# A change to a kernel

A Trainium2 kernel in raw Bass. Each change is traced through the code before it is run; then its result is given, and at the end why.

## The inputs

From the reference program:

~~~python
D_MODEL = 1024
BATCH = 1
SEQ = 256
DEPTH = 2
DEC_BATCH = 8
DEC_SEQ = 8
PAST_LEN = 1024
PAGE_SIZE = 128
N_MIXERS = 2
N_GDN_LAYERS = (DEPTH + 1) // 2
N_NSA_LAYERS = DEPTH // 2
RMS_EPS = 1e-6
GDN_QK_HEADS = 8
GDN_V_HEADS = 16
GDN_DK = 128
GDN_DV = 128
GDN_QK_DIM = GDN_QK_HEADS * GDN_DK
GDN_V_DIM = GDN_V_HEADS * GDN_DV
GDN_CONV_CH = 2 * GDN_QK_DIM + GDN_V_DIM
GDN_CONV_W = 4
GDN_CHUNK = 64
GDN_PROJ = GDN_CONV_CH + GDN_V_DIM + 2 * GDN_V_HEADS
NSA_HEADS = 16
NSA_KV_GROUPS = 4
NSA_GROUP_SIZE = NSA_HEADS // NSA_KV_GROUPS
NSA_DH = 64
NSA_Q_DIM = NSA_HEADS * NSA_DH
NSA_KV_DIM = NSA_KV_GROUPS * NSA_DH
NSA_N_KV = 6
NSA_N_GATES = 3
NSA_PROJ = NSA_Q_DIM + NSA_N_KV * NSA_KV_DIM + NSA_N_GATES * NSA_HEADS
CMP_STRIDE = 16
CMP_LEN = 2 * CMP_STRIDE
CMP_HIDDEN = 256
SEL_BLOCK = 64
SEL_TOPN = 8
WINDOW = 512
NSA_Q_BLOCK = 64
NEG_INF = -1e30
FORCE_SCORE = 1e9
D_FF = 2816
FFN_CONV_W = 3
kernel_name = "hybrid_gdn_nsa_convffn_step"
~~~

The reference program's inputs, by name, type and shape:

~~~text
x_prompt: float32 [1, 256, 1024]
x_sample: float32 [8, 8, 1024]
cache_nsa_kv: float32 [1, 80, 128, 4, 4, 64]
cache_nsa_win: float32 [1, 8, 512, 2, 4, 64]
state_gdn_s: float32 [1, 8, 16, 128, 128]
state_gdn_conv: float32 [1, 8, 3, 4096]
state_ffn_conv: float32 [2, 8, 2, 2816]
page_table: int32 [8, 8]
gdn_norm: float32 [1, 1024]
gdn_w_in: float32 [1, 1024, 6176]
gdn_conv_w: float32 [1, 4, 4096]
gdn_a_log: float32 [1, 16]
gdn_dt_bias: float32 [1, 16]
gdn_out_norm: float32 [1, 128]
gdn_w_out: float32 [1, 2048, 1024]
nsa_norm: float32 [1, 1024]
nsa_w_in: float32 [1, 1024, 2608]
nsa_cmp_pe: float32 [1, 2, 32, 64]
nsa_cmp_w1: float32 [1, 2, 32, 64, 256]
nsa_cmp_w2: float32 [1, 2, 256, 64]
nsa_w_out: float32 [1, 1024, 1024]
ffn_norm: float32 [2, 1024]
ffn_w_up: float32 [2, 1024, 5632]
ffn_conv_w: float32 [2, 3, 2816]
ffn_w_down: float32 [2, 2816, 1024]
final_norm: float32 [1024]
~~~

## The kernel

This version passes the check below. Parts that the changes do not touch are left out, as marked.

~~~python
from contextlib import ExitStack
import numpy as np
import concourse.bass as bass
from concourse import mybir
ALU = mybir.AluOpType
ACT = mybir.ActivationFunctionType
F32 = mybir.dt.float32
F32R = mybir.dt.float32r
I32 = mybir.dt.int32
AX = mybir.AxisListType
P = 128
D = 1024
KD = D // P
TP, NB, TQ = 256, 8, 8
TS = NB * TQ
T = TP + TS
# ... lines 17 to 23 left out
FF = 2816
# ... lines 25 to 27 left out
HEADS, GROUPS, DH = 16, 4, 64
REP = HEADS // GROUPS
Q_DIM = HEADS * DH
# ... lines 31 to 39 left out
PCMP = PSUB - 1
# ... lines 41 to 45 left out
RING = 4
# ... lines 47 to 135 left out
        self.sem, self.order, self.at, self.first = sem, order, 0, len(order) if lag else 1 if loop else 0
        self.index = {name: n for n, name in enumerate(order)}
        assert len(self.index) == len(order)
    def step(self, name):
        assert self.order[self.at] == name, (name, self.order[self.at])
        self.at = (self.at + 1) % len(self.order)
        return 1
    def count(self, name, it=0):
        return it * len(self.order) + self.index[name] + 1 + self.first
    def all_before(self, it, extra=0):
        return it * len(self.order) + extra + self.first
class Space:
    def __init__(self, low, high, cut, size):
        self.low, self.high, self.cut, self.size, self.at = low, high, cut, size, 0
# ... lines 150 to 164 left out
def build(nc, ins, outs, where, base_cols):
    ctx = ExitStack()
    with ctx:
        def sem(name):
            return ctx.enter_context(nc.semaphore(name))
        def steps(name, order, loop=False, lag=False):
            return Steps(sem(name), order, loop, lag)
        size, cut = 53072, 22840
# ... lines 173 to 176 left out
        psum = ctx.enter_context(nc.psum_tensor("psum", [P, 8, 512], F32))
# ... lines 178 to 248 left out
        for tb, rows in ((0, P), (1, P), (2, TS)):
# ... lines 250 to 268 left out
        S1 = dict(pe=steps("turned", [f"g{n}" for n in range(7)] + ["sum"] + [f"g{n}" for n in range(7, NTURN)]),
                  dve=steps("turned_copied_dve", ["g0", "g2", "half0", "quarter0", "tile0", "g4", "half1", "quarter1", "tile1",
                                                  "half2", "quarter2", "tile2", "g6", "inverse"] + [f"scaled{k}" for k in range(KD)]),
                  act=steps("turned_copied_act", ["g1", "square0", "g3", "square1", "g5", "square2", "root", "g7", "g8", "g9", "g10", "g11"]))
# ... lines 273 to 287 left out
            pe.matmul(psum[:, SUM_BANK, 0:T], ones, rinv, start=True, stop=True).then_inc(pe_steps.sem, pe_steps.step("sum"))
# ... lines 289 to 370 left out
                self.pe_steps = steps(f"{name}_summed", ["sum"])
# ... lines 372 to 398 left out
                pe.matmul(psum[:, SUM_BANK, 0:T], ones, rinv, start=True, stop=True).then_inc(self.pe_steps.sem, self.pe_steps.step("sum"))
            def act_root(self, act):
                act.wait_ge(self.pe_steps.sem, self.pe_steps.count("sum"))
# ... lines 402 to 437 left out
        def stream(sp, name, source, only=None):
# ... lines 439 to 494 left out
        def multiply_unit(pe, name, i, j, tile, high, low, kn, lanes=(0, 1), from_tile=None):
            w = UNITS[name][0] + j
            pe.wait_ge(lo_done, w + 4 * i + 1)
            lo, hi = ring_lo[w % RING], (hi_wide if "down" in name else hi_ring)[w % RING]
# ... lines 499 to 562 left out
        def pe_gdn_in(pe):
# ... lines 564 to 579 left out
            for half in range(2):
                for k in range(KD):
                    cols = slice(half * VH, (half + 1) * VH)
# ... lines 583 to 681 left out
        def dve_gates(dve):
# ... lines 683 to 722 left out
            turned = psum[:, 5, 0:3 * 4 * VH].rearrange("p (u c h) -> p u c h", u=3, c=4)
# ... lines 724 to 753 left out
        W3 = 3 * P
        kS = space.take(W3)
        qS = space.take(T)
        hd = []
# ... lines 758 to 765 left out
        ktok = space.take(3, P)
# ... lines 767 to 771 left out
        row_src = [hd[h]["rows"][32 * h:32 * h + VH] for h in range(2)]
        row_ones = [ones[32 * h:32 * h + VH, :] for h in range(2)]
        o_heads = qkv[:, 2 * QKH:, :]
        SMALL, LEVELS = 5, 7
        head_size = 320 + 3 * W3 + 3 * T + W3 + 2 * P + NB * P + 6 * P
        pair_of = lambda at, n: space.take(2, head_size, off=scratch + W3 + T)[:, :, at:at + n].rearrange("p h (c q j) -> p h c q j", q=4, j=32)
        at_blocks, bts_blocks = pair_of(T + W3, W3), pair_of(T + 2 * W3, W3)
        compact = [const("spare")[:, 192 * x:192 * (x + 1)] for x in range(4)]
# ... lines 780 to 786 stand in the diff
            dve=steps("core_dve", both(["bts", "d", "cd", "at1"]) + ["atc", "ya", "yb", "x0"] + both(["at2"])
# ... lines 788 to 795 stand in the diff
        w1 = space.take(2, 16, CHID, off=at)
# ... lines 797 to 800 left out
        TURNED = 2
        turned = [space.take(4 * P, off=at + x * 4 * P) for x in range(TURNED)]
        turned_low = [rounded(f"turned_low{x}", turned[x]) for x in range(TURNED)]
        at += TURNED * 4 * P
        turned_high = [rounded(f"turned_high{x}", space.take(4 * P, off=o)) for x, o in ((0, at), (1, where["spare"][0] + 768))]
# ... lines 806 to 818 left out
        cmp_out = [sem("compressed_keys_stored"), sem("compressed_values_stored")]
# ... lines 820 to 827 stand in the diff
            for v in range(2):
                sp.dma_start(w1[:, v], ins["nsa_cmp_w1"][0, v].rearrange("s d h -> (s d) h").rearrange("(c p) h -> p c h", p=P)).then_inc(w1_in, 16)
            sp.dma_start(w2_cmp, ins["nsa_cmp_w2"][0].rearrange("v (t p) d -> p (v t) d", p=P)).then_inc(w1_in, 16)
            def load_raw(g, v, x, taken=None):
                for n in range(2 * NPG):
                    page = sp.value_load(pages_sb[0:1, bass.ds(2 * NPG * g + NB * NPG * v + n, 1)], min_val=0, max_val=NPOOL - 1)
                    if n == 0 and taken is not None:
                        sp.wait_ge(C["pe"].sem, taken)
                    src = kv_sub[bass.ds(page, 1)].rearrange("o n s c -> (o n) s c")[:, 8 * x:8 * x + 8, v * KV_DIM:(v + 1) * KV_DIM]
                    sp.dma_start(raw[x][8 * n:8 * n + 8], src).then_inc(raw_in[x], 16)
            def store_pair(g, v):
                i = g + 4 * v
                for h in range(2):
# ... lines 841 to 847 stand in the diff
                    sp.dma_start(cv_dram[:, bass.ds(2 * g, 2), :], cv_stage).then_inc(cmp_out[1], 16)
            def next_raw(g, v, x, i):
                load_raw(g, v, x, taken=C["pe"].count(f"t{4 * x + 3}", i))
            def load_w1_values(m):
                sp.wait_ge(C["pe"].sem, C["pe"].count(f"u{m}", 3))
                rows = ins["nsa_cmp_w1"][0, 1].rearrange("s d h -> (s d) h").rearrange("(a c p) h -> c p a h", p=P, a=2)
                sp.dma_start(w1[:, 0].rearrange("p (a c) h -> p c a h", a=2)[:, m], rows[m]).then_inc(w1_values_in[m], 16)
            new = outs["gdn_s_sample"].rearrange("l b h k v -> (l h) k b v")
            first = outs["gdn_s_prompt"].rearrange("l b h k v -> (l b h) k v")
            for x in range(2):
                load_raw(0, 0, x)
            for v in range(2):
# ... lines 860 to 867 left out
# ... lines 868 to 874 stand in the diff
# ... lines 875 to 881 left out
        def pe_bias_columns(pe):
            pe.wait_ge(bias_act, 1)
            for t in range(2):
# ... lines 885 to 921 stand in the diff
                        for e in range(2):
                            g = 2 * x + e
                            last = pe.matmul(psum[64 * e:64 * e + DH, T_BANK, x * NC2:(x + 1) * NC2], w2_cmp[:, t, :],
                                             cmp_hid[t][:, group_at(g):group_at(g) + NC2], start=(t == 0), stop=(t == 1))
            else:
                for g in range(GROUPS):
                    for t in range(2):
                        for b in range(2):
# ... lines 930 to 1005 stand in the diff
                    pe.wait_ge(dve_steps.sem, dve_steps.count(ready, i))
                    pe.matmul(psum[0:32, bank, 4 * P - 8:4 * P], compact[1 if name == "cp" else 3][:, 0:32], ident[:, 0:8], start=True, stop=True)
                    for h, c in blocks_of:
                        for q in range(4):
# ... lines 1010 to 1021 stand in the diff
                    pe.wait_ge(dve_steps.sem, dve_steps.count(f"Y{h}" if k == SMALL else f"x{k - 1}{h}", i))
# ... lines 1023 to 1029 stand in the diff
                        pe.wait_ge(dve_steps.sem, dve_steps.count(f"p{k}{h}", i))
                        for c0, n in chunk[:2]:
                            last = pe.matmul(psum[:, A_BANK[h], c0:c0 + n], d["Y"][:, c0:c0 + P], d["P"][:, c0:c0 + n], start=True, stop=True)
                        last.then_inc(pe_steps.sem, pe_steps.step(f"x{k}{h}"))
                for h in range(2):
# ... lines 1035 to 1038 left out
                    for c0, n in chunk[:2]:
# ... lines 1040 to 1047 stand in the diff
                for u in range(3):
                    last = pe.transpose(psum[:, A_BANK[h], u * P:(u + 1) * P], hd[h]["v"][:, u * P:(u + 1) * P], ident)
# ... lines 1050 to 1056 stand in the diff
                for b in range(4):
                    for x in range(2):
                        for e in range(2):
                            last = pe.matmul(psum[64 * x + 32 * e:64 * x + 32 * e + 32, B_BANK[h], 3 * P:4 * P], kqmask[:, e, b, x, :],
                                             hd[h]["S0"][:, 4 * e + b, :], start=(b == 0), stop=(b == 3))
                last.then_inc(pe_steps.sem, pe_steps.step(f"ks{h}"))
            for h in range(2):
                d = hd[h]
                pe.wait_ge(dve_steps.sem, dve_steps.count(f"rs{h}", i))
                pe.wait_ge(act_steps.sem, act_steps.count(f"r{h}", i))
# ... lines 1067 to 1073 stand in the diff
                pe.wait_ge(act_steps.sem, act_steps.count(f"qs{h}", i))
                pe.matmul(psum[:, B_BANK[h], 0:P], d["kdec"][:, 0, :], d["vn"][:, 0, :], start=True, stop=True).then_inc(pe_steps.sem, pe_steps.step(f"s1{h}"))
            turn_rows(pe, i, 7)
            for h in range(2):
# ... lines 1078 to 1089 stand in the diff
                pe.matmul(psum[:, B_BANK[h], 3 * P:4 * P], d["kdec"][:, 1, :], d["vn"][:, 1, :], start=True, stop=True).then_inc(pe_steps.sem, pe_steps.step(f"s2{h}"))
            for h in range(2):
                d, o = hd[h], psum[:, A_BANK[h], :]
                pe.matmul(o[:, 0:P], d["vn"][:, 0, :], d["qkd"][:, 0:P], start=True, stop=True)
                pe.matmul(o[:, P:TP], d["vn"][:, 1, :], d["qkd"][:, P:TP], start=True, stop=False)
# ... lines 1095 to 1101 stand in the diff
                pe.wait_ge(act_steps.sem, act_steps.count(f"o{h}", i))
                pe.wait_ge(dve_steps.sem, dve_steps.count(f"s2{h}", i))
                for x, b in ((0, A_BANK[h]), (1, B_BANK[h])):
# ... lines 1105 to 1114 stand in the diff
            act.wait_ge(bias_pe, 1)
            act.copy(bias_rows, psum[:, 6, 0:CHID]).then_inc(bias_act, 1)
            act.wait_ge(bias_pe, 2)
            act.copy(pe_bias, psum[:, 4, 0:4]).then_inc(bias_act, 1)
# ... lines 1119 to 1155 stand in the diff
                for u in range(3):
                    r = P if u < 2 else TS
                    last = act.activation(hd[h]["R"][0:r, u, :], psum[0:r, A_BANK[h], u * P:(u + 1) * P], ACT.Copy,
                                          scale=gtok[0:r, u, C_B, bass.ds(2 * i + h, 1)])
                last.then_inc(act_steps.sem, act_steps.step(f"r{h}"))
            for h in range(2):
# ... lines 1162 to 1169 stand in the diff
            act.wait_ge(S5["pool"].sem, S5["pool"].count("kmask", i))
            for x in ("k", "q"):
# ... lines 1172 to 1178 stand in the diff
            dve_steps, pe_steps, act_steps, pool_steps = S5["dve"], S5["pe"], S5["act"], S5["pool"]
            dve.sem_inc(dve_steps.sem, dve_steps.first - 4)
            for h in range(2):
                rows_of(dve, 0, h).then_inc(dve_steps.sem, 2)
            dve.memset(kS[:, T:W3], 0.0).then_inc(pads, 1)
            for h in hd:
                for name in ("v", "at", "bts", "Y"):
                    dve.memset(h[name][:, T:W3], 0.0).then_inc(pads, 1)
# ... lines 1187 to 1190 left out
            with dve.Fori(0, QKH) as i:
                for h in range(2):
                    dve.wait_ge(pe_steps.sem, pe_steps.count(f"rows{h}", i))
                    dve.tensor_tensor(hd[h]["bts"][:, 0:T], psum[:, B_BANK[h], 0:T], const("strict3"), ALU.mult).then_inc(dve_steps.sem, dve_steps.step(f"bts{h}"))
# ... lines 1195 to 1197 left out
                        last = dve.tensor_scalar(hd[h]["dec"][:, c0:c0 + n], psum[:, A_BANK[h], c0:c0 + n], col(P, u, C_G, i, h), 0.0,
                                                 ALU.subtract, ALU.min)
# ... lines 1200 to 1202 left out
                    dve.tensor_tensor(hd[h]["dec"], hd[h]["dec"], const("causal3"), ALU.mult).then_inc(dve_steps.sem, dve_steps.step(f"cd{h}"))
# ... lines 1204 to 1206 left out
                        dve.wait_ge(pe_steps.sem, pe_steps.count("gram", i))
# ... lines 1208 to 1258 left out
                        dve.tensor_tensor(pair(hd[h]["P"][:, 0:n]), pair(psum[:, A_BANK[h], 0:n]),
                                          const(f"level{k}").unsqueeze(1).to_broadcast([P, 2, P]), ALU.mult).then_inc(dve_steps.sem, dve_steps.step(f"p{k}{h}"))
# ... lines 1261 to 1283 left out
                for h in range(2):
                    dve.wait_ge(pe_steps.sem, pe_steps.count(f"v1{h}", i))
                    dve.tensor_copy(hd[h]["vn"][:, 1, :], psum[:, B_BANK[h], 2 * P:3 * P]).then_inc(dve_steps.sem, dve_steps.step(f"vn1{h}"))
                for h in range(2):
# ... lines 1288 to 1290 left out
                    dve.scalar_tensor_tensor(out=hd[h]["S"][:, 1, :], in0=hd[h]["S"][:, 0, :], scalar=hd[h]["egc"][:, TP - 1:TP],
                                                    in1=psum[:, B_BANK[h], 3 * P:4 * P], op0=ALU.mult, op1=ALU.add).then_inc(dve_steps.sem, dve_steps.step(f"s2{h}"))
# ... lines 1293 to 1295 left out
                for h in range(2):
                    dve.wait_ge(pe_steps.sem, pe_steps.count(f"snew{h}", i))
                    dve.wait_ge(pool_steps.sem, pool_steps.count(f"s0g{h}", i))
# ... lines 1299 to 1310 stand in the diff
        def split_w1(pool, v, m):
            part = lambda ap: ap.rearrange("p (a c) h -> p c a h", a=2)[:, m]
            if v:
                pool.wait_ge(w1_values_in[m], 16)
# ... lines 1315 to 1331 stand in the diff
                last = pool.tensor_tensor(kqmask[:, :, :, x, :], four.unsqueeze(1).to_broadcast([P, 2, 4, 32]),
                                          src[:, TP:T].rearrange("p (e c) -> p e c", e=2).unsqueeze(2).to_broadcast([P, 2, 4, 32]), ALU.mult)
            last.then_inc(pool_steps.sem, pool_steps.step("kmask"))
            pool.wait_ge(state_out, STATES * i + 16)
# ... lines 1336 to 1351 stand in the diff
        SPREAD_BANKS = (4, 5, 6, 7)
        S6 = dict(pe=steps("gate_norm_pe", [f"sum{g}" for g in range(8)] + [f"wide{j}" for j in range(VH)]),
                  act=steps("gate_norm_act", [f"sq{g}" for g in range(8)] + ["root"]),
                  dve=steps("gate_norm_dve", [f"gated{g}" for g in range(4)] + ["inv"] + [f"out{j}" for j in range(VH)]))
        o_hi = rounded("gated_high", o_heads)
        o_lo = rounded("gated_low", z)
        def act_gate_norm(act):
            for g in range(8):
                if g >= 2:
                    act.wait_ge(S6["pe"].sem, S6["pe"].count(f"sum{g - 2}"))
# ... lines 1362 to 1416 left out
        def ffn_stage(l, norm, next_norm):
# ... lines 1418 to 1426 left out
            rows = space.take(FF, parts=18, off=dead)
# ... lines 1428 to 1446 left out
            def pe(eng):
                def unit(i, j, from_tile=None):
                    multiply_unit(eng, up, i, j, tile, h_high, lambda k: low_rounded[:, k, :], KD, from_tile=from_tile)
                def turn_tail(i, j, done):
# ... lines 1451 to 1453 left out
                    ins_ = eng.transpose(psum[0:nt, 4, j * P:(j + 1) * P], tails[:, j, 0:nt], ident)
# ... lines 1455 to 1568 left out
        def nsa_stages():
# ... lines 1570 to 1607 left out
            def stream_in(sp):
                w0 = UNITS["nsa_in"][0]
                w = ins["nsa_w_in"][0].rearrange("(k p) n -> p k n", p=P)
                for n in range(10):
                    sp.wait_ge(unit_done, w0 + n - RING + 1)
                    sl = slot(w0 + n)[:, 0:KD * 256]
                    if n < 4:
                        c0 = (n // 2) * 512 + (n % 2) * P
                        views = [(sl.rearrange("p (k r h d) -> p k r h d", k=KD, r=2, h=2)[:, :, r, h, :],
                                  w[:, :, c0 + 256 * h + DH * r:c0 + 256 * h + DH * (r + 1)]) for h in range(2) for r in range(2)]
                    else:
                        c0 = Q_DIM + (n - 4) * 256
# ... lines 1620 to 1637 left out
            def dve_in(dve):
                for n in range(10):
                    for l in range(2):
                        dve.wait_ge(tile_done[l], product_count("nsa_in", n // 4, n % 4, l))
                        src = bank("nsa_in", n % 4, l)[:, 0:T]
                        if n < 4:
                            ins_ = dve.scalar_tensor_tensor(out=qT[:, 2 * n + l, :], in0=src, scalar=float(DH) ** -0.5, in1=rinv, op0=ALU.mult, op1=ALU.mult)
# ... lines 1645 to 1875 left out
            X_BANK, T_BANK_K, Y_BANK, Z_BANK, P_BANK = (0, 1, 2), 3, 4, 5, (6, 7)
# ... lines 1877 to 2370 left out
            def copy(eng, kind):
                for n in range(6):
                    if n % 2 == (kind == "dve"):
                        dst, src = y[:, n // 2, 512 * (n % 2):512 * (n % 2) + 512], psum[:, Y_BANK[n], :]
                        scale = inv_rows[:, n // 2:n // 2 + 1]
                        ins_ = eng.tensor_scalar(dst, src, scale, None, ALU.mult) if kind == "dve" else eng.activation(dst, src, ACT.Copy, scale=scale)
                        ins_.then_inc(s[kind].sem, s[kind].step(f"g{n}"))
# ... lines 2378 to 2594 left out
def kernel(**inputs):
# ... lines 2596 to 2607 left out
    outs = {name: nc.dram_tensor(f"out_{name}_dram", shape, _mybir.dt.float32, kind="ExternalOutput").ap()
# ... lines 2609 to 2612 left out
~~~

## The check

Each version is built for the chip and then run in the instruction-level simulator with its race detector on. The run must end, and the outputs must be finite and agree with the reference within bounds. A version can fail by a data race, a semaphore race, a deadlock, NaN or inf, wrong values, a read of memory that it has not written, or a refusal by the build. The simulator fills memory that was never written with NaN and refuses most reads of bytes that still belong to an earlier tile.

## Change 1, to the kernel above

~~~diff
--- before.py
+++ after.py
@@ -780,7 +780,7 @@
         at_c, X_c, Y_c, P_c = (x.rearrange("p (h c j) -> p h c j", h=2, c=3) for x in compact)
         both = lambda names: [f"{x}{h}" for x in names for h in range(2)]
         S5 = dict(
-            pe=steps("core_pe", ["gram0", "ktok", "gram"] + both(["rows"])
+            pe=steps("core_pe", ["gram0", "gram"] + both(["rows"]) + ["ktok"]
                      + [f"{x}{k}" for k in range(1, SMALL) for x in ("cp", "cx")]
                      + [f"{x}{k}{h}" for k in range(SMALL, LEVELS) for x in "pxy" for h in range(2) if not (x == "x" and k == LEVELS - 1)]
                      + both(["vtok", "ks", "v0", "s1", "ks1", "v1", "s2", "o"]) + both(["snew"]), lag=True),
@@ -788,8 +788,8 @@
                       + ["cp1"] + both(["qkd"]) + ["cx1", "cy1"] + both(["qd"]) + [f"{x}{k}" for k in range(2, SMALL) for x in ("cp", "cx", "cy")]
                       + both(["X", "Y"]) + [f"{x}{k}{h}" for k in range(SMALL, LEVELS) for x in "pxy" for h in range(2) if not (x == "x" and k == LEVELS - 1)]
                       + both(["rs", "vn0", "vns", "s1", "r1", "vn1", "s2", "row"]) + both(["snew"]), lag=True),
-            act=steps("core_act", both(["v"]) + ["ktok"] + both(["egc", "dec", "kdec", "r"]) + both(["qs"]) + both(["o"]) + ["k", "q"], lag=True),
-            pool=steps("core_pool", ["lo0", "lo1", "kmask"] + [f"lo{m}" for m in range(2, 7)] + ["s0g0", "s0g1", "lo7", "spread0", "spread1"], lag=True))
+            act=steps("core_act", both(["egc", "dec"]) + ["ktok"] + both(["v", "kdec", "r"]) + both(["qs"]) + both(["o"]) + ["k", "q"], lag=True),
+            pool=steps("core_pool", ["lo1", "kmask"] + [f"lo{m}" for m in range(2, 7)] + ["s0g0", "s0g1", "lo7", "spread0", "spread1", "lo0next"], lag=True))
         NC2 = 2 * NCMP
         UNITS_CMP = NB
         at = idle_at
@@ -820,8 +820,18 @@
         raw_in = [sem("raw_first_half_in"), sem("raw_second_half_in")]
         bias_pe, bias_act = sem("pe_bias_product"), sem("pe_bias_copied")
         C = dict(
-            pe=steps("cmp_pe", ["t0", "t1", "u0"] + [x for m in range(2, 8) for x in (f"t{m}", f"u{m - 1}")] + ["h0", "u7", "o"], lag=True),
-            act=steps("cmp_act", [f"{x}{m}" for m in range(8) for x in "cr"] + ["h0", "h1", "s"], loop=True))
+            pe=steps("cmp_pe", ["t1", "u0", "o_prev", "t2", "u1"] + [x for m in range(3, 8) for x in (f"t{m}", f"u{m - 1}")] + ["t0next", "h0", "u7"], lag=True),
+            act=steps("cmp_act", ["c1", "r1", "s_prev"] + [f"{x}{m}" for m in range(2, 8) for x in "cr"] + ["c0next", "r0next", "h0", "h1"], lag=True))
+        def c_count(eng, name, u):
+            if name in ("t0", "c0", "r0"):
+                if isinstance(u, int) and u == 0:
+                    return C[eng].first - (name == "c0")
+                return C[eng].count(f"{name}next", u - 1)
+            if name in ("o", "s"):
+                return C[eng].count(f"{name}_prev", u + 1)
+            return C[eng].count(name, u)
+        def low_rows_count(m, u):
+            return S5["pool"].count("lo0next", u - 1) if m == 0 else S5["pool"].count(f"lo{m}", u)
         H_BANK, T_BANK = (5, 6), 7
         def sp_compress(sp):
             sp.wait_ge(ab_done, 1)
@@ -841,7 +851,7 @@
                     sp.wait_ge(S5["dve"].sem, S5["dve"].count(f"snew{h}", i))
                     sp.dma_start(new[bass.ds(2 * i + h, 1)].rearrange("o k b v -> (o k) b v"), hd[h]["S0"]).then_inc(state_out, 16)
                     sp.dma_start(first[bass.ds(2 * i + h, 1)].rearrange("o k v -> (o k) v"), hd[h]["S"][:, 1, :]).then_inc(state_out, 16)
-                sp.wait_ge(C["act"].sem, C["act"].count("s", i))
+                sp.wait_ge(C["act"].sem, c_count("act", "s", i))
                 if v == 0:
                     sp.dma_start(ck_dram[:, :, bass.ds(NC2 * g, NC2)], ck_stage).then_inc(cmp_out[0], 16)
                 else:
@@ -868,7 +878,7 @@
                 store_pair(3, v)
                 if v == 0:
                     next_raw(0, 1, 1, 3)
-            sp.wait_ge(C["pe"].sem, C["pe"].count("o", UNITS_CMP - 1))
+            sp.wait_ge(C["pe"].sem, c_count("pe", "o", UNITS_CMP - 1))
         bias_rows = const("spare")[:, 768:768 + CHID]
         def pe_bias_products(pe):
             pe.wait_ge(w1_in, 48)
@@ -885,37 +895,50 @@
                 for odd in range(2):
                     last = pe.matmul(psum[:, 4, t:4:2], bias_rows[:, t * P:(t + 1) * P], ident[:, 32 * odd:32 * odd + 65:64], start=(odd == 0), stop=(odd == 1))
             last.then_inc(bias_pe, 1)
-        def turn_rows(pe, u, m):
+        def turn_rows(pe, u, m, first=False):
             if m % 4 == 0:
                 pe.wait_ge(raw_in[m // 4], 256 * (u + 1))
-            pe.wait_ge(C["act"].sem, C["act"].count(f"c{m - 1}", u) if m else C["act"].all_before(u))
+            if m == 0:
+                if not first:
+                    pe.wait_ge(C["act"].sem, c_count("act", "c7", u - 1))
+            elif m == 2 and not first:
+                pe.wait_ge(C["act"].sem, c_count("act", "s", u - 1))
+            else:
+                pe.wait_ge(C["act"].sem, c_count("act", f"c{m - 1}", u))
             for j in range(4):
                 c0 = (j % 2) * P
                 last = pe.transpose(psum[:, T_BANK, j * P:(j + 1) * P], raw[m // 4][:, 2 * (m % 4) + j // 2, c0:c0 + P], ident)
-            last.then_inc(C["pe"].sem, C["pe"].step(f"t{m}"))
+            last.then_inc(C["pe"].sem, C["pe"].step(f"t{m}" if m else "t0next") if m or not first else 1)
         HIGH_FIRST = ([(t, half, part) for t in range(2) for half in range(2) for part in ("low_weights", "high_weights")]
                       + [(t, half, "low_rows") for t in range(2) for half in range(2)])
-        def hidden_part(pe, u, v, n):
+        def hidden_part(pe, u, v, n, none_follows=None):
             m, piece = n // 4, n % 4
             if piece == 0:
                 pe.wait_ge(w1_split, 8 * v + m + 1)
-                pe.wait_ge(C["act"].sem, C["act"].count(f"r{m}", u))
+                pe.wait_ge(C["act"].sem, c_count("act", f"r{m}", u))
+                if m == 0:
+                    pe.wait_ge(C["act"].sem, c_count("act", "h1", u - 1))
             for t, half, part in HIGH_FIRST[3 * piece:3 * piece + 3]:
                 if part == "low_rows" and t == 0 and half == 0:
-                    pe.wait_ge(S5["pool"].sem, S5["pool"].count(f"lo{m}", u))
+                    pe.wait_ge(S5["pool"].sem, low_rows_count(m, u))
                 weights = w1_low if part == "low_weights" else w1_high
                 rows = (turned_low if part == "low_rows" else turned_high)[m % TURNED][:, 8 * half:8 * half + 4 * NC2]
                 last = pe.matmul(psum[:, H_BANK[t], 0:4 * NC2], weights[:, 8 * half + m, t * P:(t + 1) * P], rows,
                                  start=(m == 0 and half == 0 and part == "low_weights"), stop=(m == 7 and half == 1 and part == "low_rows"))
                 if part == "low_rows" and half == 1:
                     if t == 1:
-                        last.then_inc(C["pe"].sem, C["pe"].step(f"u{m}"))
+                        done = C["pe"].step(f"u{m}")
+                        if none_follows:
+                            done += C["pe"].step(none_follows)
+                        last.then_inc(C["pe"].sem, done)
                     elif m == 7:
                         last.then_inc(C["pe"].sem, C["pe"].step("h0"))
         def group_at(g):
             return (4 * (g % 2) + 2 * (g // 2)) * NCMP
-        def compressed_rows(pe, u, v):
-            pe.wait_ge(C["act"].sem, C["act"].count("h1", u))
+        def compressed_rows(pe, u, v, last_unit=False):
+            pe.wait_ge(C["act"].sem, c_count("act", "h1", u))
+            if not last_unit:
+                pe.wait_ge(C["act"].sem, c_count("act", "c1", u + 1))
             if v == 0:
                 for x in range(GROUPS // 2):
                     for t in range(2):
@@ -930,76 +953,87 @@
                             c0 = group_at(g) + b * NCMP
                             last = pe.matmul(psum[64 * b:64 * b + NCMP, T_BANK, g * DH:(g + 1) * DH], cmp_hid[t][:, c0:c0 + NCMP],
                                              w2_cmp[:, 2 + t, :], start=(t == 0), stop=(t == 1))
-            last.then_inc(C["pe"].sem, C["pe"].step("o"))
-        def copy_turned_rows(act, u, m):
-            act.wait_ge(C["pe"].sem, C["pe"].count(f"t{m}", u))
-            act.wait_ge(C["pe"].sem, C["pe"].count(f"u{m - 2}", u) if m >= 2 else C["pe"].count(f"u{m + 6}", u - 1))
+            last.then_inc(C["pe"].sem, 1 if last_unit else C["pe"].step("o_prev"))
+        def copy_turned_rows(act, u, m, first=False, none_follow=()):
+            act.wait_ge(C["pe"].sem, c_count("pe", f"t{m}", u))
+            act.wait_ge(C["pe"].sem, c_count("pe", f"u{m - 2}", u) if m >= 2 else c_count("pe", f"u{m + 6}", u - 1))
+            step = lambda x: 1 if first else C["act"].step(f"{x}{m}" if m else f"{x}0next")
             for s2 in range(2):
                 for g2 in range(2):
                     src = psum[64 * g2:64 * g2 + DH, T_BANK, 256 * s2:256 * (s2 + 1)].rearrange("p (x n) -> p n x", x=4)
                     dst = turned[m % TURNED][64 * s2:64 * s2 + DH].rearrange("p (n g x) -> p n g x", g=2, x=4)[:, :, g2, :]
                     last = act.copy(dst, src)
-            last.then_inc(C["act"].sem, C["act"].step(f"c{m}"))
-            act.wait_ge(C["act"].sem, C["act"].count(f"c{m}", u))
-            act.copy(turned_high[m % TURNED], turned[m % TURNED]).then_inc(C["act"].sem, C["act"].step(f"r{m}"))
+            last.then_inc(C["act"].sem, step("c"))
+            act.wait_ge(C["act"].sem, c_count("act", f"c{m}", u))
+            act.copy(turned_high[m % TURNED], turned[m % TURNED]).then_inc(C["act"].sem, step("r") + sum(C["act"].step(x) for x in none_follow))
         def hidden_silu(act, u, v, t):
             act.wait_ge(C["pe"].sem, C["pe"].count("h0" if t == 0 else "u7", u))
-            act.wait_ge(C["pe"].sem, C["pe"].count("o", u - 1))
+            act.wait_ge(C["pe"].sem, c_count("pe", "o", u - 1))
             act.activation(cmp_hid[t].rearrange("p (x n) -> p x n", x=8), psum[:, H_BANK[t], 0:4 * NC2].rearrange("p (n x) -> p x n", x=8), ACT.Silu, bias=pe_bias[:, 2 * v + t:2 * v + t + 1]).then_inc(C["act"].sem, C["act"].step(f"h{t}"))
-        def stage_compressed(act, g, u, v):
-            act.wait_ge(C["pe"].sem, C["pe"].count("o", u))
+        def stage_compressed(act, g, u, v, last_unit=False):
+            act.wait_ge(C["pe"].sem, c_count("pe", "o", u))
             act.wait_ge(cmp_out[v], 16 * (g + 1))
             if v == 0:
                 ins_ = act.copy(ck_stage, psum[:, T_BANK, 0:2 * NC2].rearrange("p (a b) -> p a b", a=2))
             else:
                 for b in range(2):
                     ins_ = act.copy(cv_stage[:, b, :], psum[64 * b:64 * b + NCMP, T_BANK, 0:KV_DIM])
-            ins_.then_inc(C["act"].sem, C["act"].step("s"))
+            ins_.then_inc(C["act"].sem, 1 if last_unit else C["act"].step("s_prev"))
         state_in, state_out, pads = sem("states_in"), sem("states_out"), sem("core_pads")
         GQ_BANK, A_BANK, B_BANK = 0, (1, 3), (2, 4)
         G_COLS, Q_COLS = slice(P * 3, P * 3 + TS), slice(P * 3 + TS, P * 4)
         STATES = 64
         def pe_core(pe):
             pe.sem_inc(S5["pe"].sem, S5["pe"].first)
-            pe.sem_inc(C["pe"].sem, C["pe"].first)
+            pe.sem_inc(C["pe"].sem, C["pe"].first - 1)
             pe.wait_ge(pads, 11)
             pe_bias_columns(pe)
             pe.wait_ge(bias_act, 2)
-            for v in range(2):
-                with pe.Fori(0, 4) as g:
-                    pe_core_pair(pe, g + 4 * v, v)
-        def pe_core_pair(pe, i, v):
+            turn_rows(pe, 0, 0, first=True)
+            pe_core_pair(pe, 0, 0, "first")
+            with pe.Fori(1, 4) as i:
+                pe_core_pair(pe, i, 0)
+            pe_core_pair(pe, 4, 1)
+            with pe.Fori(5, 7) as i:
+                pe_core_pair(pe, i, 1)
+            pe_core_pair(pe, 7, 1, "last")
+            compressed_rows(pe, 7, 1, last_unit=True)
+        def pe_core_pair(pe, i, v, place=None):
+            before = 0 if place != "first" and (v == 0 or isinstance(i, int) and i == 4) else 1
             pe_steps, dve_steps, act_steps, pool_steps = S5["pe"], S5["dve"], S5["act"], S5["pool"]
             chunk = [(0, P), (P, P), (TP, TS)]
             def fill(lo, hi):
                 for n in range(lo, hi):
-                    hidden_part(pe, i, v, n)
+                    hidden_part(pe, i, v, n, {("first", 3): "o_prev", ("last", 27): "t0next"}.get((place, n)))
             pe.wait_ge(act_steps.sem, act_steps.count("q", i - 1))
             pe.wait_ge(dve_steps.sem, dve_steps.count("qkd1", i - 1))
             for rhs, b in ((kS, 0), (qS, 1)):
                 for c0, n in chunk[:2]:
                     last = pe.matmul(psum[:, GQ_BANK, b * TP + c0:b * TP + c0 + n], kS[:, c0:c0 + P], rhs[:, c0:c0 + n], start=True, stop=True)
             last.then_inc(pe_steps.sem, pe_steps.step("gram0"))
+            turn_rows(pe, i, 1)
+            fill(0, 1)
             pe.wait_ge(dve_steps.sem, dve_steps.all_before(i))
+            for rhs, cols in ((kS, G_COLS), (qS, Q_COLS)):
+                last = pe.matmul(psum[:, A_BANK[0], cols], kS[:, TP:TP + P], rhs[:, TP:T], start=True, stop=True)
+            last.then_inc(pe_steps.sem, pe_steps.step("gram"))
+            for q, banks in ((0, A_BANK), (1, B_BANK)):
+                for h in range(2):
+                    last = pe.matmul(psum[:, banks[h], 0:T], row_ones[h], row_src[h][:, q, :], start=True, stop=True)
+                    if q == 1:
+                        last.then_inc(pe_steps.sem, pe_steps.step(f"rows{h}"))
+            fill(1, 4)
+            if place != "first":
+                compressed_rows(pe, i - 1, before)
+            pe.wait_ge(dve_steps.sem, dve_steps.count("bts1", i))
             for u in range(3):
                 last = pe.transpose(psum[:, B_BANK[1], u * P:(u + 1) * P], kS[:, u * P:(u + 1) * P], ident)
             last.then_inc(pe_steps.sem, pe_steps.step("ktok"))
-            for rhs, cols in ((kS, G_COLS), (qS, Q_COLS)):
-                last = pe.matmul(psum[:, A_BANK[0], cols], kS[:, TP:TP + P], rhs[:, TP:T], start=True, stop=True)
-            last.then_inc(pe_steps.sem, pe_steps.step("gram"))
-            turn_rows(pe, i, 0)
-            pe.wait_ge(dve_steps.sem, dve_steps.all_before(i))
-            for q, banks in ((0, A_BANK), (1, B_BANK)):
-                for h in range(2):
-                    if q == 1 and h == 1:
-                        pe.wait_ge(act_steps.sem, act_steps.count("ktok", i))
-                    last = pe.matmul(psum[:, banks[h], 0:T], row_ones[h], row_src[h][:, q, :], start=True, stop=True)
-                    if q == 1:
-                        last.then_inc(pe_steps.sem, pe_steps.step(f"rows{h}"))
-            turn_rows(pe, i, 1)
-            fill(0, 4)
-            turn_rows(pe, i, 2)
-            fill(4, 8)
+            turn_rows(pe, i, 2, first=place == "first")
+            fill(4, 10)
+            turn_rows(pe, i, 3)
+            fill(10, 12)
+            pe.wait_ge(act_steps.sem, act_steps.count("ktok", i))
             for k in range(1, SMALL):
                 blocks_of = [(h, c) for h in range(2) for c in range(3 if k < 3 else 2)]
                 for name, bank, a, b, ready in (("cp", B_BANK[0], at_c, X_c, "x0" if k == 1 else f"cy{k - 1}"), ("cx", B_BANK[1], Y_c, P_c, f"cp{k}")):
@@ -1010,12 +1044,11 @@
                             r = slice(32 * q, 32 * q + 32)
                             last = pe.matmul(psum[r, bank, 32 * (3 * h + c):32 * (3 * h + c) + 32], a[r, h, c, :], b[r, h, c, :], start=True, stop=True)
                     last.then_inc(pe_steps.sem, pe_steps.step(f"{name}{k}"))
-                    n = 8 + 2 * (k - 1) + (name == "cx")
-                    if n % 4 == 1:
-                        turn_rows(pe, i, 3 + (n - 8) // 4)
+                    n = 12 + 2 * (k - 1) + (name == "cx")
                     fill(n, n + 1)
-            turn_rows(pe, i, 5)
-            fill(16, 18)
+                    if n in (13, 17):
+                        turn_rows(pe, i, 4 if n == 13 else 5)
+            fill(20, 21)
             for k in range(SMALL, LEVELS):
                 for h in range(2):
                     d = hd[h]
@@ -1023,7 +1056,7 @@
                     for c0, n in chunk[:2]:
                         last = pe.matmul(psum[:, A_BANK[h], c0:c0 + n], d["at"][:, c0:c0 + P], d["X"][:, c0:c0 + n], start=True, stop=True)
                     last.then_inc(pe_steps.sem, pe_steps.step(f"p{k}{h}"))
-                fill(18 if k == SMALL else 20, 19 if k == SMALL else 21)
+                fill(21 if k == SMALL else 23, 22 if k == SMALL else 24)
                 if k < LEVELS - 1:
                     for h in range(2):
                         d = hd[h]
@@ -1040,8 +1073,8 @@
                         last = pe.matmul(psum[:, B_BANK[h], c0:c0 + n], d["P"][:, c0:c0 + P], d["Y"][:, c0:c0 + n], start=True, stop=True)
                     last.then_inc(pe_steps.sem, pe_steps.step(f"y{k}{h}"))
                 if k == SMALL:
-                    fill(19, 20)
                     turn_rows(pe, i, 6)
+                    fill(22, 23)
             for h in range(2):
                 pe.wait_ge(act_steps.sem, act_steps.count(f"v{h}", i))
                 pe.wait_ge(dve_steps.sem, dve_steps.count(f"p{LEVELS - 1}{h}", i))
@@ -1050,7 +1083,7 @@
                 last.then_inc(pe_steps.sem, pe_steps.step(f"vtok{h}"))
             for h in range(2):
                 if h == 0:
-                    fill(21, 22)
+                    fill(24, 25)
                     pe.wait_ge(pool_steps.sem, pool_steps.count("kmask", i))
                     pe.wait_ge(state_in, 32 * (i + 1))
                 pe.wait_ge(dve_steps.sem, dve_steps.count(f"y{LEVELS - 1}{h}", i))
@@ -1067,7 +1100,7 @@
                 pe.matmul(psum[:, A_BANK[h], 0:P], d["Y"][:, 0:P], d["R"][:, 0, :], start=True, stop=True)
                 last = pe.matmul(psum[0:TS, A_BANK[h], P:2 * P], d["Y"][0:TS, TP:T], d["R"][0:TS, 2, :], start=True, stop=True)
                 last.then_inc(pe_steps.sem, pe_steps.step(f"v0{h}"))
-            fill(22, 24)
+            fill(25, 27)
             for h in range(2):
                 d = hd[h]
                 pe.wait_ge(dve_steps.sem, dve_steps.count(f"vn0{h}", i))
@@ -1078,12 +1111,14 @@
                 d = hd[h]
                 pe.wait_ge(dve_steps.sem, dve_steps.count(f"s1{h}", i))
                 pe.matmul(psum[:, B_BANK[h], P:2 * P], kS[:, P:2 * P], d["S"][:, 0, :], start=True, stop=True).then_inc(pe_steps.sem, pe_steps.step(f"ks1{h}"))
-            fill(24, 26)
+            fill(27, 28)
             for h in range(2):
                 d = hd[h]
                 pe.wait_ge(dve_steps.sem, dve_steps.count(f"r1{h}", i))
                 pe.matmul(psum[:, B_BANK[h], 2 * P:3 * P], d["Y"][:, P:2 * P], d["R"][:, 1, :], start=True, stop=True).then_inc(pe_steps.sem, pe_steps.step(f"v1{h}"))
-            fill(26, 28)
+            if place != "last":
+                turn_rows(pe, i + 1, 0)
+            fill(28, 30)
             for h in range(2):
                 d = hd[h]
                 pe.wait_ge(dve_steps.sem, dve_steps.count(f"vn1{h}", i))
@@ -1095,7 +1130,7 @@
                 pe.matmul(o[:, P:TP], d["S"][:, 0, :], d["qd"][:, P:TP], start=False, stop=True)
                 last = pe.matmul(o[:, TP:T], d["vn"][:, 2, :], d["qkd"][:, TP:T], start=True, stop=True)
                 last.then_inc(pe_steps.sem, pe_steps.step(f"o{h}"))
-            fill(28, 32)
+            fill(30, 32)
             for h in range(2):
                 d = hd[h]
                 pe.wait_ge(pool_steps.sem, pool_steps.count(f"spread{h}", i))
@@ -1105,10 +1140,9 @@
                     r = slice(32 * x, 32 * x + 32)
                     last = pe.matmul(psum[:, b, :], d["kdec"][r, 2, :], d["spread"][r].rearrange("p a b -> p (a b)"), start=True, stop=True)
                 last.then_inc(pe_steps.sem, pe_steps.step(f"snew{h}"))
-            compressed_rows(pe, i, v)
         def act_core(act):
             act.sem_inc(S5["act"].sem, S5["act"].first - 2)
-            act.sem_inc(C["act"].sem, 1)
+            act.sem_inc(C["act"].sem, C["act"].first - 2)
             act.sem_inc(state_out, 16)
             act.sem_inc(cmp_out[0], 16)
             act.sem_inc(cmp_out[1], 16)
@@ -1119,37 +1153,47 @@
             act.wait_ge(bias_act, 2)
             for x in ("k", "q"):
                 take(act, 0, x).then_inc(S5["act"].sem, 1)
-            for v in range(2):
-                with act.Fori(0, 4) as g:
-                    act_core_pair(act, g, g + 4 * v, v)
+            copy_turned_rows(act, 0, 0, first=True)
+            act_core_pair(act, 0, 0, 0, "first")
+            with act.Fori(1, 4) as i:
+                act_core_pair(act, i, i, 0)
+            act_core_pair(act, 4, 4, 1)
+            with act.Fori(5, 7) as i:
+                act_core_pair(act, i - 4, i, 1)
+            act_core_pair(act, 3, 7, 1, "last")
+            stage_compressed(act, 3, 7, 1, last_unit=True)
         def take(act, i, x):
             if x == "k":
                 return act.copy(kS[:, 0:T], one(qkv[:, bass.ds(QKH + i, 1), :]))
             return act.copy(qS, one(qkv[:, bass.ds(i, 1), :]))
-        def act_core_pair(act, g, i, v):
+        def act_core_pair(act, g, i, v, place=None):
             act_steps, dve_steps, pe_steps = S5["act"], S5["dve"], S5["pe"]
+            copy_turned_rows(act, i, 1, none_follow=("s_prev",) if place == "first" else ())
+            for h in range(2):
+                act.wait_ge(pe_steps.sem, pe_steps.count(f"rows{h}", i))
+                act.wait_ge(S5["pool"].sem, S5["pool"].all_before(i))
+                act.activation(hd[h]["egc"], psum[:, A_BANK[h], 0:T], ACT.Exp).then_inc(act_steps.sem, act_steps.step(f"egc{h}"))
+            if isinstance(i, int) and i == 4:
+                stage_compressed(act, 3, 3, 0)
+            elif place != "first":
+                stage_compressed(act, g - 1, i - 1, v)
+            for h in range(2):
+                act.wait_ge(dve_steps.sem, dve_steps.count(f"d{h}", i))
+                act.activation(hd[h]["dec"], hd[h]["dec"], ACT.Exp).then_inc(act_steps.sem, act_steps.step(f"dec{h}"))
+            act.wait_ge(pe_steps.sem, pe_steps.count("ktok", i))
+            act.copy(ktok, psum[:, B_BANK[1], 0:W3].rearrange("p (u c) -> p u c", u=3)).then_inc(act_steps.sem, act_steps.step("ktok"))
+            copy_turned_rows(act, i, 2)
             act.wait_ge(S5["pool"].sem, S5["pool"].count("spread1", i - 1))
             act.wait_ge(pe_steps.sem, pe_steps.all_before(i))
             for h in range(2):
                 act.copy(hd[h]["v"][:, 0:T], one(qkv[:, bass.ds(2 * QKH + 2 * i + h, 1), :])).then_inc(act_steps.sem, act_steps.step(f"v{h}"))
-            act.wait_ge(pe_steps.sem, pe_steps.count("ktok", i))
-            act.copy(ktok, psum[:, B_BANK[1], 0:W3].rearrange("p (u c) -> p u c", u=3)).then_inc(act_steps.sem, act_steps.step("ktok"))
-            copy_turned_rows(act, i, 0)
-            for h in range(2):
-                act.wait_ge(pe_steps.sem, pe_steps.count(f"rows{h}", i))
-                act.wait_ge(S5["pool"].sem, S5["pool"].all_before(i))
-                act.activation(hd[h]["egc"], psum[:, A_BANK[h], 0:T], ACT.Exp).then_inc(act_steps.sem, act_steps.step(f"egc{h}"))
-            for h in range(2):
-                act.wait_ge(dve_steps.sem, dve_steps.count(f"d{h}", i))
-                act.activation(hd[h]["dec"], hd[h]["dec"], ACT.Exp).then_inc(act_steps.sem, act_steps.step(f"dec{h}"))
-            copy_turned_rows(act, i, 1)
-            copy_turned_rows(act, i, 2)
+            copy_turned_rows(act, i, 3)
             act.wait_ge(act_steps.sem, act_steps.count("ktok", i))
             for h in range(2):
                 for u in range(3):
                     last = act.activation(hd[h]["kdec"][:, u, :], ktok[:, u, :], ACT.Copy, scale=gtok[:, u, C_E, bass.ds(2 * i + h, 1)])
                 last.then_inc(act_steps.sem, act_steps.step(f"kdec{h}"))
-            for m in range(3, 6):
+            for m in range(4, 7):
                 copy_turned_rows(act, i, m)
             for h in range(2):
                 act.wait_ge(pe_steps.sem, pe_steps.count(f"vtok{h}", i))
@@ -1162,8 +1206,9 @@
                 act.wait_ge(pe_steps.sem, pe_steps.count(f"ks{h}", i))
                 act.activation(hd[h]["vn"][TS:P, 2, :], psum[TS:P, B_BANK[h], 3 * P:4 * P], ACT.Copy,
                                scale=gtok[TS:P, 2, C_N, bass.ds(2 * i + h, 1)]).then_inc(act_steps.sem, act_steps.step(f"qs{h}"))
-            copy_turned_rows(act, i, 6)
-            copy_turned_rows(act, i, 7)
+            copy_turned_rows(act, i, 7, none_follow=("c0next", "r0next") if place == "last" else ())
+            if place != "last":
+                copy_turned_rows(act, i + 1, 0)
             for h in range(2):
                 act.wait_ge(pe_steps.sem, pe_steps.count(f"o{h}", i))
                 act.copy(one(o_heads[:, bass.ds(2 * i + h, 1), :]), psum[:, A_BANK[h], 0:T]).then_inc(act_steps.sem, act_steps.step(f"o{h}"))
@@ -1172,7 +1217,6 @@
                 take(act, i + 1, x).then_inc(act_steps.sem, act_steps.step(x))
             hidden_silu(act, i, v, 0)
             hidden_silu(act, i, v, 1)
-            stage_compressed(act, g, i, v)
         def rows_of(dve, i, h):
             return dve.tensor_scalar(row_src[h], rows4[:, 0:2, :], ident[0:VH, bass.ds(2 * i + h, 1)], None, ALU.mult)
         def dve_core(dve):
@@ -1299,12 +1343,14 @@
                     x = hd[h]["S0"].rearrange("p (x a) b -> p x (a b)", x=2)
                     dve.tensor_tensor(x, x, psum[:, A_BANK[h]:A_BANK[h] + 2, :], ALU.add).then_inc(dve_steps.sem, dve_steps.step(f"snew{h}"))
         def pool_core(pool):
-            pool.sem_inc(S5["pool"].sem, S5["pool"].first)
-            for v in range(2):
-                if v:
-                    pool_core_pair(pool, 0, 4, 1, split=True)
-                with pool.Fori(v, 4) as g:
-                    pool_core_pair(pool, g, g + 4 * v, v)
+            pool.sem_inc(S5["pool"].sem, S5["pool"].first - 1)
+            low_rows(pool, 0, 0).then_inc(S5["pool"].sem, 1)
+            with pool.Fori(0, 4) as i:
+                pool_core_pair(pool, i, 0)
+            pool_core_pair(pool, 4, 1, split=True)
+            with pool.Fori(5, 7) as i:
+                pool_core_pair(pool, i, 1)
+            pool_core_pair(pool, 7, 1, is_last=True)
             pool.wait_ge(state_out, STATES * QKH + 16)
             for v in range(2):
                 pool.wait_ge(cmp_out[v], 8 * UNITS_CMP + 16)
@@ -1315,17 +1361,19 @@
             pool.tensor_copy(part(w1_high), part(w1[:, 0])).then_inc(w1_rounded, 1)
             pool.wait_ge(w1_rounded, 8 * v + m + 1)
             pool.tensor_tensor(part(w1_low), part(w1[:, 0]), part(w1_high), ALU.subtract).then_inc(w1_split, 1)
-        def pool_core_pair(pool, g, i, v, split=False):
-            def low_rows(m):
+        def low_rows(pool, u, m):
+            pool.wait_ge(C["act"].sem, c_count("act", f"r{m}", u))
+            return pool.tensor_tensor(turned_low[m % TURNED], turned[m % TURNED], turned_high[m % TURNED], ALU.subtract)
+        def pool_core_pair(pool, i, v, split=False, is_last=False):
+            def low_part_of(m):
                 if split:
                     split_w1(pool, v, m)
-                pool.wait_ge(C["act"].sem, C["act"].count(f"r{m}", i))
-                pool.tensor_tensor(turned_low[m % TURNED], turned[m % TURNED], turned_high[m % TURNED], ALU.subtract).then_inc(
-                    pool_steps.sem, pool_steps.step(f"lo{m}"))
+                low_rows(pool, i, m).then_inc(pool_steps.sem, pool_steps.step(f"lo{m}"))
             pool_steps, dve_steps, pe_steps, act_steps = S5["pool"], S5["dve"], S5["pe"], S5["act"]
             st = ins["state_gdn_s"].rearrange("l b h k v -> (l h) k b v")
-            low_rows(0)
-            low_rows(1)
+            if split:
+                split_w1(pool, v, 0)
+            low_part_of(1)
             pool.wait_ge(act_steps.sem, act_steps.count("q", i - 1))
             for x, src in ((0, kS), (1, qS)):
                 four = const("col_seq").rearrange("p (b c) -> p b c", b=NB)[:, 0:4, 0:32]
@@ -1336,16 +1384,18 @@
             for h in range(2):
                 pool.dma_start(hd[h]["S0"], st[bass.ds(2 * i + h, 1)].rearrange("o k b v -> (o k) b v")).then_inc(state_in, 16)
             for m in range(2, 7):
-                low_rows(m)
+                low_part_of(m)
             for h in range(2):
                 pool.wait_ge(pe_steps.sem, pe_steps.count(f"ks{h}", i))
                 pool.tensor_tensor(hd[h]["S0"], hd[h]["S0"],
                                    hd[h]["egc"][:, TP + TQ - 1:T:TQ].unsqueeze(2).to_broadcast([P, NB, P]), ALU.mult).then_inc(pool_steps.sem, pool_steps.step(f"s0g{h}"))
-            low_rows(7)
+            low_part_of(7)
             for h in range(2):
                 pool.wait_ge(dve_steps.sem, dve_steps.count(f"vns{h}", i))
                 pool.tensor_tensor(hd[h]["spread"][0:TS], hd[h]["vn"][0:TS, 2, :].unsqueeze(1).to_broadcast([TS, 4, P]),
                                    const("tok_four", TS).unsqueeze(2).to_broadcast([TS, 4, P]), ALU.mult).then_inc(pool_steps.sem, pool_steps.step(f"spread{h}"))
+            if not is_last:
+                low_rows(pool, i + 1, 0).then_inc(pool_steps.sem, pool_steps.step("lo0next"))
         space.at = scratch
         sq6 = [space.take(2, T) for _ in range(2)]
         inv16 = space.take(T, parts=VH)
~~~

### Trace

1. The hunks in order.
 - S5 orders: "ktok" moves behind "rows" on PE and behind "dec" on ACT; pool's "lo0" becomes "lo0next".
 - C orders: t0, c0/r0, o and s become "t0next", "c0next"/"r0next", "o_prev", "s_prev"; act changes from loop to lag. `c_count` and `low_rows_count` translate names.
 - SP: waits for s and o go through `c_count`.
 - `turn_rows`, `hidden_part`, `compressed_rows`, `copy_turned_rows`, `stage_compressed`: new waits, bulk increments, first and last variants (T_BANK 7, H_BANK 5 and 6, turned slots).
 - PE, ACT and pool drivers: loops split into 0, 1..3, 4, 5..6, 7.
 - PE pair body: ktok in B_BANK[1] after bts1; fills move; o of unit i-1 runs in pair i; t0 of i+1 runs in pair i.
 - ACT and pool pair bodies: matching moves.

2. Does each `step` meet its name in order, or does the builder's assert fire? PE in one pair issues t1; u0 at n=3; o_prev; t2; u1 at n=7; t3; u2 at n=11; t4 after n=13; u3 at n=15; t5 after n=17; u4 at n=19; t6 before n=22; u5 at n=23; t7; u6 at n=27; t0next; h0 and u7 at n=31. That is the list exactly. In pair 0, n=3 steps u0 and "o_prev" together; in pair 7, n=27 steps u6 and "t0next". No assert fires.

3. ACT's C names: c1, r1, s_prev, c2..r7, c0next, r0next, h0, h1. Pair 0 adds s_prev to r1, and pair 7 adds both next names to r7. S5 on ACT issues egc, dec, ktok, v, kdec, r, qs, o, k, q, as listed. Pool leaves lo0next unstepped in pair 7, at the end of the order, so nothing asserts there either.

4. Start values. PE's C order has 5+10+3 = 18 names, so first = 18. `pe.sem_inc(C["pe"].sem, C["pe"].first - 1)` gives 17, and the first t0 adds 1: 18. `c_count("pe","t0",0)` is 18. ACT's order has 3+12+2+2 = 19 names: 17, then c0 gives 18 and r0 gives 19; the waits are 18 and 19. Pool has 13: 12, then lo0 gives 13; `count("lo0next", -1)` = -13+12+1+13 = 13. All three agree.

5. Does the first pair stall? t1 waits c0 at 18. n=0 waits r0 at 19 and h1 of unit -1, count -19+18+1+19 = 19, which is met. c1 waits t1 = 19 and u7 of unit -1 = 18. n=2 waits lo0 = 13. ACT's egc waits pool all_before(0) = 13, met. After n=3 PE stands at 21. `hidden_silu` of unit 0 waits o of unit -1 = `count("o_prev", 0)` = 2+1+18 = 21, met. Pair 0 runs as far as the printed waits go.

6. T_BANK between owners, middle trip i=2. t1 writes after c0. `compressed_rows(pe, 1, before)` waits h1 of unit 1 and c1 of unit 2, so the copy out of bank 7 is over. t2 waits s of unit 1, whose ACT copy comes behind c1. t0next waits c7. Each handover on bank 7 rests on a completion increment attached to the reading copy; the Trainium skill's PSUM page asks for a guard by bank, and this gives it.

7. B_BANK[1]: rows1 is written, DVE reads it for bts1, and `pe.wait_ge(dve_steps.sem, dve_steps.count("bts1", i))` holds the ktok transposes back. cp1 and cx1 come after `act_steps.count("ktok", i)`. The moved product has its reader and successor both fenced.

8. H_BANK: the n=0 matmul of unit i clears the banks' bits; the added wait on h1 of unit i-1 puts both silu reads ahead of it. turned[0] is rewritten by c0 of i+1 after u6 of unit i, which is beyond the last use of slot 0 (m=6) by PE; PE's u6 itself waited pool's lo6, so pool is done with it as well.

9. Entry to pair 4: n=0 waits w1_split 9, from pool's `split_w1(pool, v, 0)`, which needs `load_w1_values`. Its place on SP relative to `store_pair(3, 0)` lies in lines left out; no finding is drawn from it.

10. Now the last unit. Pairs 0 to 7 each add 18 to PE's semaphore, the bulk increments included: 18 + 8·18 = 162 after u7 of pair 7. Then `compressed_rows(pe, 7, 1, last_unit=True)` executes `last.then_inc(C["pe"].sem, 1 if last_unit else C["pe"].step("o_prev"))`. That gives 163.

11. What does the reader wait for? `stage_compressed(act, 3, 7, 1, last_unit=True)` does `act.wait_ge(C["pe"].sem, c_count("pe", "o", u))` with u = 7. `c_count` returns `C["pe"].count("o_prev", 8)` = 8·18 + index 2 + 1 + 18 = 165. The names t1 and u0 of a ninth unit precede o_prev in the order and are never counted. Is there another increment? The printed increments on this semaphore are the initial 17, the t, u, h0 and o steps, and nothing follows on PE in `pe_core`. 163 stays below 165.

12. The same on ACT: 19 + 8·19 = 171 after h1 of pair 7; the last stage would add 1, making 172, while `store_pair(3, 1)` on SP waits `c_count("act","s",7)` = 8·19 + 2 + 1 + 19 = 174. SP's closing wait on `c_count("pe", "o", UNITS_CMP - 1)` is again 165. So the shortage appears in three waits: ACT stops first, SP stops with it, and pool stops on `cmp_out` in its closing waits.

13. Does unit 3's o or s suffer in the same way? It is stepped inside pair 4: PE reaches 18+4·18+3 = 93, and `count("o_prev", 4)` = 72+3+18 = 93. Only the tail falls short. The bulk increments at the two ends make up all the other absent names; the two ninth-unit names in front of o_prev and s_prev have no such increment.

14. Weighing: orders, start values and bank fences hold where printed. The tail wait of 165 against a final 163 does not depend on any schedule, and no printed increment can meet it. The forecast is a hang after pair 7, with ACT waiting for PE's compressed rows and SP waiting behind it; no certain earlier fault shows.

Verdict before the run: it deadlocks (chance of passing: 4 in 100).

### Result

The version deadlocked.

~~~text
DeadlockException: Deadlock detected!
simulate(): machine quiescent with 17 timeline(s) still parked — deadlock:
  core 0 I-12158: parked on SemWait { wait: SyncWait { sync_type: semaphore, id: 158, ant_name: Some("cmp_pe"), wait_mode: sem_ge_imm, wait_value: Some(165), wait_reg: None }, receive_overhead_ns: 4 }
  core 0 I-14095: parked on SemWait { wait: SyncWait { sync_type: semaphore, id: 113, ant_name: Some("stage_closed"), wait_mode: sem_ge_imm, wait_value: Some(16), wait_reg: None }, receive_overhead_ns: 7 }
  core 0 I-16405: parked on SemWait { wait: SyncWait { sync_type: semaphore, id: 153, ant_name: Some("compressed_values_stored"), wait_mode: sem_ge_imm, wait_value: Some(80), wait_reg: None }, receive_overhead_ns: 8 }
[cut]
~~~

## Trying a fix

Steps 10 to 13 found this fault: `I-12158` is parked on `cmp_pe` at 165, where the final total is 163. Both `last_unit` increments must be `index + 1`, or 3: PE goes 162 to 165, and ACT, equally short, 171 to 174. The message is cut after three parked waits.

~~~diff
--- before.py
+++ after.py
@@ -954,5 +954,5 @@
                             last = pe.matmul(psum[64 * b:64 * b + NCMP, T_BANK, g * DH:(g + 1) * DH], cmp_hid[t][:, c0:c0 + NCMP],
                                              w2_cmp[:, 2 + t, :], start=(t == 0), stop=(t == 1))
-            last.then_inc(C["pe"].sem, 1 if last_unit else C["pe"].step("o_prev"))
+            last.then_inc(C["pe"].sem, C["pe"].index["o_prev"] + 1 if last_unit else C["pe"].step("o_prev"))
         def copy_turned_rows(act, u, m, first=False, none_follow=()):
             act.wait_ge(C["pe"].sem, c_count("pe", f"t{m}", u))
@@ -979,5 +979,5 @@
                 for b in range(2):
                     ins_ = act.copy(cv_stage[:, b, :], psum[64 * b:64 * b + NCMP, T_BANK, 0:KV_DIM])
-            ins_.then_inc(C["act"].sem, 1 if last_unit else C["act"].step("s_prev"))
+            ins_.then_inc(C["act"].sem, C["act"].index["s_prev"] + 1 if last_unit else C["act"].step("s_prev"))
         state_in, state_out, pads = sem("states_in"), sem("states_out"), sem("core_pads")
         GQ_BANK, A_BANK, B_BANK = 0, (1, 3), (2, 4)
~~~

PE's last compressed product now brings its semaphore to 165, and ACT's last stage brings its own to 174, so ACT, SP and the pool engine's closing waits can pass. No wait counts an intermediate total, and each jump rests on the completion of the data it announces. No buffer or order changes. The remaining risk is a race or a wrong value that the hang hid, in the moved work or in left-out lines. Chance of passing: 88 in 100.

The patched version passed the check.

The run confirms that the closing waits of ACT, SP and the pool engine are now met and that the outputs agree with the reference; the patched version was not run on a chip. The patch cures the fault and gives up no overlap. "must be `index + 1`" is too strong: `c_count` could instead ask for the lower totals in the last unit. Neither edit was run alone.

## Why change 1 failed

The rule is the code's own: `count` includes every name that stands ahead of the asked one in the order, so a bare last increment falls short of that count unless those names are supplied too. Before the change `o` and `s` were stepped inside each pair, the last pair included, so their counts never reached into a ninth unit.

A chip would hang as well (not run): the rule is the code's own count, and the Trainium skill's page on debugging hangs lists an unsatisfiable semaphore wait as a cause.

The trace in hindsight. The forecast was right. Steps 10 and 11 decided it, and step 12's totals for ACT recount as well.

Two details are false, and neither touches the verdict. Step 1 gives pool the same loop split as PE and ACT, but pool keeps `with pool.Fori(0, 4) as i:` for pairs 0 to 3. Step 8 says that the n=0 matmul clears both hidden banks, but n=0 takes only the first three entries of `HIGH_FIRST`, all with t = 0. The t = 1 matmul with `start` set, which clears the second bank's bits, comes at n=1, still behind the wait on `h1`.

Step 9 left the order around `load_w1_values` open because its place lies in left-out lines. The run got as far as the tail wait, and the patched version alters only the two `last_unit` increments, so that doubt is settled for the simulator. The same holds for the PSUM handovers of steps 6 to 8. No second fault showed.

To carry over. When a step is renamed into the next iteration's cycle and its last instance is issued after the loop with a bare increment, compare the semaphore's final total with the helper's count for that last unit, including every name ahead of it in the order.
